# Attention stage: context query tiles interleaved with latent ones, with results addressed by place instead of by turn

A Trainium2 kernel in raw Bass, reviewed for correctness before it was run.

## The reference

~~~python
import math
import jax, jax.numpy as jnp
from jax import lax
import numpy as np
D_MODEL = 1024
BATCH = 1
SEQ = 512
DEPTH = 2
CTX_LEN = 256
GRID_W = 64
HA = 8
DH_A = 64
DV_A = 2 * DH_A
D_A = HA * DV_A
ROPE_BASE = 10000.0
Q_BLOCK = 128
F_GROUPS = 4
F_GROUP_W = 128
D_F = F_GROUPS * F_GROUP_W
HC = 8
HS_C = 64
D_C = HC * HS_C
LORA_W = 64
LORA_A = 64
LORA_G = 128
D_CS = 2 * D_C + 2 * LORA_W + 2 * LORA_A
D_CO = D_C + LORA_G
N_BRANCH = 3
D_FF = 2816
CONV_W = 3
LN_EPS = 1e-5
GN_EPS = HS_C * 1e-5
HEAD_NORM_EPS = 1e-5
IN_GROUPS = (('q', HA * 2 * DH_A), ('k', HA * 2 * DH_A), ('v', D_A), ('f', D_F),
             ('cs', D_CS), ('co', D_CO), ('gate', N_BRANCH * D_MODEL))
D_IN = 2 * HA * 2 * DH_A + D_A + D_F + D_CS + D_CO + N_BRANCH * D_MODEL
kernel_name = 'hybrid_diffattn_fnet_rwkv7_prefix_block'
def _ln_plain(x):
    xf = x.astype(jnp.float32)
    mu = jnp.mean(xf, axis=-1, keepdims=True)
    var = jnp.mean(jnp.square(xf - mu), axis=-1, keepdims=True)
    return ((xf - mu) * lax.rsqrt(var + LN_EPS)).astype(x.dtype)
def _layernorm(x, g, b):
    return _ln_plain(x) * g + b
def _modulate(x, shift, scale):
    return _ln_plain(x) * (1.0 + scale) + shift
def _in_proj(h, w_in, names=None):
    out, off = {}, 0
    for name, width in IN_GROUPS:
        if names is None or name in names:
            out[name] = h @ w_in[:, off:off + width]
        off += width
    return out
def _shift_prev(x):
    return jnp.pad(x, ((0, 0), (1, 0), (0, 0)))[:, :-1]
def _shift_next(x):
    return jnp.pad(x, ((0, 0), (0, 1), (0, 0)))[:, 1:]
def _token_shift(p, mu):
    return p + mu[0] * (_shift_prev(p) - p) + mu[1] * (_shift_next(p) - p)
def _dwconv3(x, w, b):
    return w[0] * _shift_prev(x) + w[1] * x + w[2] * _shift_next(x) + b
def _rope_angles(n_tokens):
    rows = n_tokens // GRID_W
    row = jnp.repeat(jnp.arange(rows), GRID_W).astype(jnp.float32)
    col = jnp.tile(jnp.arange(GRID_W), rows).astype(jnp.float32)
    n_freq = DH_A // 4
    inv = ROPE_BASE ** (-jnp.arange(n_freq, dtype=jnp.float32) / n_freq)
    ang = jnp.stack([row[:, None] * inv, col[:, None] * inv], axis=1)
    return jnp.cos(ang), jnp.sin(ang)
def _apply_rope(x, cos, sin):
    sh = x.shape
    xr = x.reshape(sh[:-1] + (2, 2, DH_A // 4))
    x1, x2 = xr[..., 0, :], xr[..., 1, :]
    c = cos[None, :, None, None].astype(x.dtype)
    s = sin[None, :, None, None].astype(x.dtype)
    return jnp.stack([x1 * c - x2 * s, x2 * c + x1 * s], axis=-2).reshape(sh)
def _diff_attend(parts, lam):
    scale = DH_A ** -0.5
    s = jnp.concatenate([jnp.einsum('bqhcd,bkhcd->bhcqk', q, k).astype(jnp.float32) for q, k, _ in parts], axis=-1) * scale
    p = jax.nn.softmax(s, axis=-1)
    a = (p[:, :, 0] - lam * p[:, :, 1]).astype(parts[0][2].dtype)
    out, off = None, 0
    for _, k, v in parts:
        n = k.shape[1]
        t = jnp.einsum('bhqk,bkhe->bqhe', a[..., off:off + n], v)
        out = t if out is None else out + t
        off += n
    return out
def _latent_diff_attn(q, k, v, kc, vc, cos, sin, lam):
    B, T = q.shape[:2]
    qr = _apply_rope(q, cos, sin)
    kr = _apply_rope(k, cos, sin)
    nb = T // Q_BLOCK
    def to_blocks(t):
        return jnp.moveaxis(t.reshape((B, nb, Q_BLOCK) + t.shape[2:]), 1, 0)
    def blk(qs):
        q_rot, q_plain = qs
        return _diff_attend([(q_rot, kr, v), (q_plain, kc, vc)], lam)
    o = lax.map(blk, (to_blocks(qr), to_blocks(q)))
    return jnp.moveaxis(o, 0, 1).reshape((B, T) + o.shape[3:])
def _diff_out(o, subln_g, lam_init):
    B, T = o.shape[:2]
    of = o.astype(jnp.float32)
    of = of * lax.rsqrt(jnp.mean(jnp.square(of), axis=-1, keepdims=True) + HEAD_NORM_EPS) * subln_g * (1.0 - lam_init)
    return of.reshape(B, T, D_A).astype(o.dtype)
def _fourier(pf):
    B, T, _ = pf.shape
    z = jnp.fft.fftn(pf.astype(jnp.float32).reshape(B, T, F_GROUPS, F_GROUP_W), axes=(1, 3), norm='ortho')
    return z.real.reshape(B, T, D_F).astype(pf.dtype)
def _heads(t):
    return t.reshape(t.shape[:-1] + (HC, HS_C))
def _l2norm_heads(t):
    th = _heads(t).astype(jnp.float32)
    th = th / jnp.maximum(jnp.sqrt(jnp.sum(jnp.square(th), axis=-1, keepdims=True)), 1e-12)
    return th.reshape(t.shape).astype(t.dtype)
def _two(t):
    return jnp.broadcast_to(t, (2,) + t.shape)
def _dir_stack(t):
    return _heads(jnp.stack([t[0], jnp.flip(t[1], axis=1)]))
def _wkv_scan(decay, kd, v, kk, b, s0, r=None):
    xs = [decay, kd, v, kk, b] + ([r] if r is not None else [])
    xs = tuple(jnp.moveaxis(t.astype(jnp.float32), 2, 0) for t in xs)
    def step(s, inp):
        w_t, k_t, v_t, kk_t, b_t = inp[:5]
        sk = jnp.einsum('dbhvk,dbhk->dbhv', s, kk_t)
        s = s * w_t[..., None, :] - sk[..., None] * b_t[..., None, :] + v_t[..., None] * k_t[..., None, :]
        y = jnp.einsum('dbhvk,dbhk->dbhv', s, inp[5]) if len(inp) == 6 else None
        return s, y
    s_fin, y = lax.scan(step, s0.astype(jnp.float32), xs)
    return s_fin, (None if y is None else jnp.moveaxis(y, 0, 2))
def _rwkv_state_inputs(cs, lp):
    B, T, _ = cs.shape
    k, v, wd, ad = jnp.split(cs, [D_C, 2 * D_C, 2 * D_C + 2 * LORA_W], axis=-1)
    wd = wd.reshape(B, T, 2, LORA_W)
    ad = ad.reshape(B, T, 2, LORA_A)
    wlog = -jax.nn.softplus(-(lp['w0'][:, None, None, :] + jnp.einsum('btdr,drc->dbtc', jnp.tanh(wd), lp['w2'])).astype(jnp.float32)) - 0.5
    decay = jnp.exp(-jnp.exp(wlog))
    a = jax.nn.sigmoid(lp['a0'][:, None, None, :] + jnp.einsum('btdr,drc->dbtc', ad, lp['a2']))
    kk = _l2norm_heads(k * lp['k_k'])
    kd = k * (1.0 + (a - 1.0) * lp['k_a'])
    b = kk * a
    return v, decay, kd, kk, b
def _rwkv_branch(cs, co, s0, lp, want_out):
    B, T, _ = cs.shape
    v, decay, kd, kk, b = _rwkv_state_inputs(cs, lp)
    scan_in = [_dir_stack(t) for t in (decay, kd, _two(v), _two(kk), b)]
    if not want_out:
        s_fin, _ = _wkv_scan(*scan_in, s0)
        return s_fin, None
    r, gd = jnp.split(co, [D_C], axis=-1)
    s_fin, y = _wkv_scan(*scan_in, s0, r=_dir_stack(_two(r)))
    y = y[0] + jnp.flip(y[1], axis=1)
    mu = jnp.mean(y, axis=-1, keepdims=True)
    var = jnp.mean(jnp.square(y - mu), axis=-1, keepdims=True)
    yn = (y - mu) * lax.rsqrt(var + GN_EPS) * _heads(lp['ln_w']) + _heads(lp['ln_b'])
    bonus = jnp.sum(_heads(r)[None] * _heads(kd) * lp['r_k'], axis=(0, -1))[..., None] * _heads(v)
    g = jax.nn.sigmoid(gd) @ lp['g2']
    return s_fin, (yn.astype(v.dtype) + bonus).reshape(B, T, D_C) * g
def _merge(gate_pre, o_a, o_f, o_c, lp):
    g = jax.nn.sigmoid(gate_pre).reshape(gate_pre.shape[:-1] + (N_BRANCH, D_MODEL))
    y = g[..., 0, :] * (o_a @ lp['w_pa']) + g[..., 1, :] * (o_f @ lp['w_pf']) + g[..., 2, :] * (o_c @ lp['w_pc'])
    return y @ lp['w_o']
def _ctx_mixer(hc, lp, lam, lam_init, want_out):
    B, L, _ = hc.shape
    P = _in_proj(hc, lp['w_in'], None if want_out else ('k', 'v', 'cs'))
    k = P['k'].reshape(B, L, HA, 2, DH_A)
    v = P['v'].reshape(B, L, HA, DV_A)
    cs = _token_shift(P['cs'], lp['mu'][:, :D_CS])
    s0 = jnp.zeros((2, B, HC, HS_C, HS_C), jnp.float32)
    if not want_out:
        s_fin, _ = _rwkv_branch(cs, None, s0, lp, False)
        return (k, v, s_fin), None
    co = _token_shift(P['co'], lp['mu'][:, D_CS:])
    s_fin, o_c = _rwkv_branch(cs, co, s0, lp, True)
    q = P['q'].reshape(B, L, HA, 2, DH_A)
    o_a = _diff_out(_diff_attend([(q, k, v)], lam), lp['subln'], lam_init)
    o_f = _fourier(P['f'])
    return (k, v, s_fin), _merge(P['gate'], o_a, o_f, o_c, lp)
def _latent_mixer(h, lp, lam, lam_init, cache, cos, sin):
    kc, vc, s_ctx = cache
    B, T, _ = h.shape
    P = _in_proj(h, lp['w_in'])
    q = P['q'].reshape(B, T, HA, 2, DH_A)
    k = P['k'].reshape(B, T, HA, 2, DH_A)
    v = P['v'].reshape(B, T, HA, DV_A)
    o_a = _diff_out(_latent_diff_attn(q, k, v, kc, vc, cos, sin, lam), lp['subln'], lam_init)
    o_f = _fourier(P['f'])
    cs = _token_shift(P['cs'], lp['mu'][:, :D_CS])
    co = _token_shift(P['co'], lp['mu'][:, D_CS:])
    _, o_c = _rwkv_branch(cs, co, s_ctx, lp, True)
    return _merge(P['gate'], o_a, o_f, o_c, lp)
def _conv_ffn(h, lp):
    u, g = jnp.split(h @ lp['ffn_up'], 2, axis=-1)
    g = _dwconv3(g, lp['ffn_conv'], lp['ffn_conv_b'])
    return (jax.nn.gelu(g, approximate=False) * u) @ lp['ffn_down']
def setup_inputs(seed: int = 0) -> dict:
    key = jax.random.key(seed)
    ks = iter(jax.random.split(key, 40))
    f32 = jnp.float32
    L, D = DEPTH, D_MODEL
    beta = (8.0 * DEPTH) ** -0.25
    def nrm(shape, scale):
        return scale * jax.random.normal(next(ks), shape, f32)
    def unif(shape, lo, hi):
        return jax.random.uniform(next(ks), shape, f32, lo, hi)
    return {
        'x': nrm((BATCH, SEQ, D), 1.0),
        'c': nrm((BATCH, D), 1.0),
        'ctx': nrm((BATCH, CTX_LEN, D), 1.0),
        'c_ctx': nrm((D,), 1.0),
        'ada_w': nrm((L, D, 6 * D), 0.5 * D ** -0.5),
        'ada_b': nrm((L, 6 * D), 0.01),
        'w_in': nrm((L, D, D_IN), D ** -0.5),
        'lam_qk': nrm((L, 4, DH_A), 0.1),
        'subln_g': 1.0 + nrm((L, DV_A), 0.02),
        'tshift_mu': unif((L, 2, D_CS + D_CO), 0.0, 0.5),
        'rw_w0': unif((L, 2, D_C), -5.0, 0.0),
        'rw_w2': nrm((L, 2, LORA_W, D_C), 0.5 * LORA_W ** -0.5),
        'rw_a0': nrm((L, 2, D_C), 0.5),
        'rw_a2': nrm((L, 2, LORA_A, D_C), 0.5 * LORA_A ** -0.5),
        'rw_g2': nrm((L, LORA_G, D_C), LORA_G ** -0.5),
        'rw_kk': 1.0 + nrm((L, D_C), 0.1),
        'rw_ka': 1.0 + nrm((L, D_C), 0.1),
        'rw_rk': nrm((L, HC, HS_C), 0.1),
        'rw_lnw': 1.0 + nrm((L, D_C), 0.02),
        'rw_lnb': nrm((L, D_C), 0.02),
        'w_pa': nrm((L, D_A, D), D_A ** -0.5),
        'w_pf': nrm((L, D_F, D), D_F ** -0.5),
        'w_pc': nrm((L, D_C, D), D_C ** -0.5),
        'w_o': nrm((L, D, D), beta * D ** -0.5),
        'ln1_g': 1.0 + nrm((L, D), 0.02),
        'ln1_b': nrm((L, D), 0.02),
        'ffn_up': nrm((L, D, 2 * D_FF), D ** -0.5),
        'ffn_conv': nrm((L, CONV_W, D_FF), CONV_W ** -0.5),
        'ffn_conv_b': nrm((L, D_FF), 0.02),
        'ffn_down': nrm((L, D_FF, D), beta * D_FF ** -0.5),
        'ln2_g': 1.0 + nrm((L, D), 0.02),
        'ln2_b': nrm((L, D), 0.02),
    }
def reference(x, c, ctx, c_ctx, ada_w, ada_b, w_in, lam_qk, subln_g, tshift_mu,
              rw_w0, rw_w2, rw_a0, rw_a2, rw_g2, rw_kk, rw_ka, rw_rk, rw_lnw, rw_lnb,
              w_pa, w_pf, w_pc, w_o, ln1_g, ln1_b, ffn_up, ffn_conv, ffn_conv_b, ffn_down,
              ln2_g, ln2_b):
    alpha = (2.0 * DEPTH) ** 0.25
    cos, sin = _rope_angles(x.shape[1])
    xc = ctx
    for i in range(DEPTH):
        last = i == DEPTH - 1
        lam_init = 0.8 - 0.6 * math.exp(-0.3 * i)
        lq = lam_qk[i].astype(jnp.float32)
        lam = jnp.exp(jnp.sum(lq[0] * lq[1])) - jnp.exp(jnp.sum(lq[2] * lq[3])) + lam_init
        lp = {'w_in': w_in[i], 'subln': subln_g[i], 'mu': tshift_mu[i],
              'w0': rw_w0[i], 'w2': rw_w2[i], 'a0': rw_a0[i], 'a2': rw_a2[i], 'g2': rw_g2[i],
              'k_k': rw_kk[i], 'k_a': rw_ka[i], 'r_k': rw_rk[i], 'ln_w': rw_lnw[i], 'ln_b': rw_lnb[i],
              'w_pa': w_pa[i], 'w_pf': w_pf[i], 'w_pc': w_pc[i], 'w_o': w_o[i],
              'ffn_up': ffn_up[i], 'ffn_conv': ffn_conv[i], 'ffn_conv_b': ffn_conv_b[i], 'ffn_down': ffn_down[i]}
        mod = [m[:, None, :] for m in jnp.split(jax.nn.silu(c) @ ada_w[i] + ada_b[i], 6, axis=-1)]
        mod_c = jnp.split(jax.nn.silu(c_ctx) @ ada_w[i] + ada_b[i], 6, axis=-1)
        cache, ctx_mix = _ctx_mixer(_modulate(xc, mod_c[0], mod_c[1]), lp, lam, lam_init, not last)
        lat_mix = _latent_mixer(_modulate(x, mod[0], mod[1]), lp, lam, lam_init, cache, cos, sin)
        x = _layernorm(alpha * x + mod[2] * lat_mix, ln1_g[i], ln1_b[i])
        x = _layernorm(alpha * x + mod[5] * _conv_ffn(_modulate(x, mod[3], mod[4]), lp), ln2_g[i], ln2_b[i])
        if not last:
            xc = _layernorm(alpha * xc + mod_c[2] * ctx_mix, ln1_g[i], ln1_b[i])
            xc = _layernorm(alpha * xc + mod_c[5] * _conv_ffn(_modulate(xc, mod_c[3], mod_c[4]), lp), ln2_g[i], ln2_b[i])
    return x
_drawn_inputs = setup_inputs
def setup_inputs(seed=0):
    import zlib
    import numpy as np
    out = dict(_drawn_inputs(seed))
    spreads = {}
    factors = {'ctx': 3.386,
     'ada_b': 8.0,
     'lam_qk': 8.0,
     'subln_g': 43.045,
     'rw_w2': 8.0,
     'rw_a0': 6.398,
     'rw_a2': 7.756,
     'rw_kk': 8.0,
     'rw_ka': 6.442,
     'rw_rk': 3.454,
     'rw_lnw': 64.0,
     'rw_lnb': 52.939,
     'ffn_conv_b': 21.412}
    for name, (base, spread) in spreads.items():
        noise = np.random.default_rng([zlib.crc32(name.encode()), seed]).standard_normal(out[name].shape)
        drawn = base * np.exp(spread * noise) if base else spread * noise
        out[name] = __import__('jax').numpy.asarray(drawn.astype(out[name].dtype))
    for name, factor in factors.items():
        out[name] = (out[name] * factor).astype(out[name].dtype)
    return out
~~~

## The kernel before

This version passed the check below.

Parts that the change does not touch are left out, as marked.

~~~python
import math
from contextlib import ExitStack, contextmanager
import numpy as np
import concourse.bass as bass
from concourse import mybir
F32 = mybir.dt.float32
I32 = mybir.dt.int32
F32R = mybir.dt.float32r
ALU = mybir.AluOpType
ACT = mybir.ActivationFunctionType
AX = mybir.AxisListType
P = 128
D_MODEL, SEQ, CTX_LEN, DEPTH, GRID_W = 1024, 512, 256, 2, 64
TOK = SEQ + CTX_LEN
KT = D_MODEL // P
LT, CT = SEQ // P, CTX_LEN // P
NT = LT + CT
HA, DH_A, DV = 8, 64, 128
F_GROUPS, F_GROUP_W = 4, 128
D_F = F_GROUPS * F_GROUP_W
HC, HS_C = 8, 64
D_C = HC * HS_C
CTILES = D_C // P
LORA_G = 128
D_CS = 2 * D_C + 4 * 64
D_CO = D_C + LORA_G
D_FF = 2816
FT = D_FF // P
LN_EPS, GN_EPS, HEAD_EPS = 1e-5, HS_C * 1e-5, 1e-5
ALPHA = (2.0 * DEPTH) ** 0.25
DECAY = math.exp(-0.5)
OFF_Q, OFF_K, OFF_V = 0, D_MODEL, 2 * D_MODEL
OFF_F = 3 * D_MODEL
OFF_C = OFF_F + D_F
OFF_G = OFF_C + D_CS + D_CO
C = 64
GCOL = CTILES * P
PA = dict(ada_b=0, mu0=48, mu1=63, w0=78, a0=86, kk=94, ka=98, rk=102, lnw=106, lnb=110, subln=114, end=115)
PB = dict(conv=0, conv_b=3 * FT, end=4 * FT)
R_K, R_V, R_W, R_A, R_R, R_G, R_KK, N_RAW = 0, 4, 8, 9, 10, 14, 15, 19
J_V, J_F, J_G, J_Q, J_K, N_PROJ = 0, 8, 12, 36, 44, 52
FILLERS = (((J_V, OFF_V, 4), (J_F, OFF_F, 2), (J_G, OFF_G, 2)),
           ((J_Q, OFF_Q, 2), (J_K, OFF_K, 2), (J_G + 4, OFF_G + 4 * P, 5)))
LEVELS = (1, 2, 4, 8, 16, 32)
# ... lines 45 to 80 left out
def stage(nc, done=None):
    sems = {}
    def sem(name):
        if name not in sems:
            sems[name] = nc.alloc_semaphore(nc.get_next_instruction_name() + "_" + name)
# ... lines 86 to 96 left out
def program(nc, A, out):
    with ExitStack() as top:
        def sb(scope, name, shape, dt=F32):
            return scope.enter_context(nc.sbuf_tensor(nc.get_next_instruction_name() + "_" + name, shape, dt))
        ps = top.enter_context(nc.psum_tensor("ps", [P, 4096], F32))
        bank = lambda b, n=512, o=0: ps[:, b * 512 + o:b * 512 + o + n]
        x_keep = nc.dram_tensor("x_keep", [P, NT, D_MODEL], F32).ap()
        raw_d = nc.dram_tensor("raw_d", [P, N_RAW, TOK], F32).ap()
        sg_d = nc.dram_tensor("sg_d", [P, 2, 2, CTILES, TOK], F32).ap()
        rot_d = nc.dram_tensor("rot_d", [2 * HA, P, SEQ], F32).ap()
        y_d = nc.dram_tensor("y_d", [P, 2, CTILES, TOK], F32).ap()
        rk_d = nc.dram_tensor("rk_d", [P, 2, CTILES, TOK], F32).ap()
        proj_d = nc.dram_tensor("proj_d", [N_PROJ, P, TOK], F32).ap()
# ... lines 110 to 115 left out
        mu_own = [sb(top, f"mu_own{l}", [P, 15]) for l in range(DEPTH)]
        nlam = [sb(top, f"nlam{l}", [P, 1]) for l in range(DEPTH)]
        subln = [sb(top, f"subln{l}", [P, 1]) for l in range(DEPTH)]
        mods = [sb(top, f"mod{l}", [P, 48, 2]) for l in range(DEPTH)]
# ... lines 120 to 161 left out
        with ExitStack() as sc, stage(nc) as (block, sem):
# ... lines 163 to 186 left out
            def _(sp):
# ... lines 188 to 193 left out
                for t in range(NT):
                    sp.dma_start(x[:, t, :], x_src[t // LT][:, t % LT, :]).then_inc(sem(f"x_in{t}"), 16)
                for dst, at, n, src in row_src[len(row_src) // DEPTH:]:
                    sp.dma_start(dst[at:at + n, :], src).then_inc(sem("rows1_in"), 16)
# ... lines 198 to 231 left out
            def _(dve):
# ... lines 233 to 257 left out
                for l in range(DEPTH):
                    lam_init = 0.8 - 0.6 * math.exp(-0.3 * l)
                    a = pa[l]
                    dve.tensor_scalar(subln[l][:, :], a[:, PA["subln"]:PA["subln"] + 1], 1.0 - lam_init, None, ALU.mult)
                    dve.tensor_tensor(nlam[l][:, :], lexp[:, l, 1:2], lexp[:, l, 0:1], ALU.subtract).then_inc(sem("half"), 1)
                    dve.tensor_tensor(mu_own[l][:, :], a[:, PA["mu0"]:PA["mu0"] + 15], a[:, PA["mu1"]:PA["mu1"] + 15],
                                      ALU.add).then_inc(sem("half"), 1)
                    dve.wait_ge(sem("half"), 2 * l + 2)
                    dve.tensor_scalar(nlam[l][:, :], nlam[l][:, :], -lam_init, None, ALU.add)
                    dve.tensor_scalar(mu_own[l][:, :], mu_own[l][:, :], -1.0, 1.0, ALU.mult, ALU.add)
        def weight_rings(sc, n_raw, n_split):
# ... lines 269 to 298 left out
        def norm(sc, block, sem, l, i_shift, i_scale, nt, h, xn, hf, rings):
            ctx = nt - LT
            n_tok = nt * P
            mv = sb(sc, "mean_var", [P, NT, 2])
# ... lines 303 to 309 left out
            def _(dve):
# ... lines 311 to 315 left out
                dve.wait_ge(sem("n_std"), 1)
                dve.reciprocal(rs[:, 0:nt], rs[:, 0:nt]).then_inc(sem("n_rstd"), 1)
                dve.wait_ge(sem("n_rstd"), 1)
                dve.scalar_tensor_tensor(nb[:, 0:nt], mv[:, 0:nt, 0], -1.0, rs[:, 0:nt], ALU.mult, ALU.mult).then_inc(sem("n_nb"), 1)
# ... lines 320 to 357 left out
        BOTH = ((0, SEQ), (SEQ, CTX_LEN))
        LAT = ((0, SEQ),)
        def rwkv_inputs(l, h, rings, last):
            mains = (R_W, R_A, 0, 1, 2, 3, R_G, 10, 11, 12, 13, 4, 5, 6, 7)
            N = len(mains)
            LORA = {p: i for i, p in enumerate((*range(6, 14), *range(19, 27)))}
            SUMS = {p: t for t, p in enumerate(range(14, 18))}
            SPREAD = {p: t for t, p in enumerate((27, 28, 29, 30))}
            with ExitStack() as s2, stage(nc) as (block, sem):
# ... lines 367 to 546 left out
                def _(dve):
# ... lines 548 to 550 left out
                    for n in range(N):
# ... lines 552 to 565 left out
                        if n == 9:
                            dve.wait_ge(sem("norm"), 1)
                            dve.tensor_scalar(inv[:, :], inv[:, :], 1e-12, None, ALU.max).then_inc(sem("inv"), 1)
                            dve.wait_ge(sem("inv"), 1)
                            dve.reciprocal(inv[:, :], inv[:, :]).then_inc(sem("inv"), 1)
                        if n == 11 and ada:
                            ada_add(dve, sem, 0, 0, 1, 7)
# ... lines 573 to 579 left out
        def rwkv_scan(l, s2, h, rings, o_w, last):
            G = [P, GCOL]
# ... lines 582 to 585 left out
            S = [sb(s2, f"S{i}", G) for i in range(3)]
            PC = sb(s2, "PC", [P, 2, 2, 2, CTILES])
# ... lines 588 to 605 left out
            N_G = NT
            at = [(SEQ, SEQ + P), (SEQ + P, SEQ)] + [(g * P, SEQ - P - g * P) for g in range(LT)]
            want = [not last] * CT + [True] * LT
            n_fm = [6 if w else 5 for w in want]
            n_pr = [6 if w else 4 for w in want]
# ... lines 611 to 641 left out
            HT = [(hh, t) for t in range(CTILES) for hh in range(2)]
# ... lines 643 to 647 left out
            with stage(nc) as (block, sem):
# ... lines 649 to 940 left out
                def _(act):
# ... lines 942 to 970 left out
                    def decays(g, d):
                        n = 4 * (2 * g + d)
                        act.wait_ge(sem("sums"), 3 * (2 * g + d) + 3)
                        act.activation(Lx[:, :], Lx[:, :], ACT.Exp, scale=-DECAY).then_inc(sem("exp"), 1)
                        if g:
                            act.wait_ge(sem("pmm"), before(n_pr, g - 1, d) + n_pr[g - 1])
                        act.activation(EN[d][:, :], L[:, :], ACT.Exp, scale=DECAY).then_inc(sem("exp"), 1)
                        last_t = C - 1 if d == 0 else 0
                        for q in range(2):
                            i = chunk_of(d, q)
                            act.activation(PC[:, g % 2, q, d, :], g3(L[:, :])[:, :, i * C + last_t], ACT.Exp, scale=-DECAY)
                        act.activation(Lr[d][:, :], Lr[d][:, :], ACT.Exp, scale=-DECAY).then_inc(sem("exp"), 1)
                        act.wait_ge(sem("exp"), n + 3)
                        act.activation(L[:, :], L[:, :], ACT.Exp, scale=-DECAY).then_inc(sem("exp"), 1)
                    copy_pieces(0, "first", some=slice(0, 2))
                    decays(0, 0)
# ... lines 987 to 1024 left out
                def _(dve):
                    def sums(g, d):
# ... lines 1027 to 1030 left out
                        if n:
                            dve.wait_ge(sem("fm"), before(n_fm, g, d))
                            dve.wait_ge(sem("exp"), 4 * n)
                        dve.tensor_tensor_scan(L[:, rev], reset[:, :], sg[d][:, rev], 0.0, ALU.mult, ALU.add).then_inc(sem("sums"), 1)
                        dve.wait_ge(sem("sums"), 3 * n + 1)
# ... lines 1036 to 1048 left out
                    def scaled(g, d):
                        n, R = 2 * g + d, rI[g % 2]
                        dve.wait_ge(sem("exp"), 4 * n + 1)
                        dve.wait_ge(sem("b"), n + 1)
                        dve.tensor_tensor(Kt[d][:, :], kkI[d][:, :], Lx[:, :], ALU.mult).then_inc(sem("fm"), 1)
                        dve.wait_ge(sem("exp"), 4 * n + 2)
                        dve.tensor_tensor(Bh[d][:, :], a[d][:, :], EN[d][:, :], ALU.mult).then_inc(sem("fm"), 1)
                        dve.wait_ge(sem("kd"), 2 * n + 2)
                        dve.tensor_tensor(EN[d][:, :], kd[d][:, :], EN[d][:, :], ALU.mult).then_inc(sem("fm"), 1)
                        dve.wait_ge(sem("exp"), 4 * n + 3)
                        dve.tensor_tensor(Bp[d][:, :], a[d][:, :], Lr[d][:, :], ALU.mult).then_inc(sem("fm"), 1)
                        dve.tensor_tensor(Lr[d][:, :], kd[d][:, :], Lr[d][:, :], ALU.mult).then_inc(sem("fm"), 1)
                        if want[g]:
                            dve.wait_ge(sem("exp"), 4 * n + 4)
                            dve.wait_ge(sem(f"r{d}"), 16 * (sum(want[:g]) + 1))
                            dve.wait_ge(sem("fm"), before(n_fm, g, d) + 4)
# ... lines 1065 to 1075 left out
                    for g in range(N_G):
# ... lines 1077 to 1124 left out
                        for q in range(2):
                            S_q, S_n = state_of(g, q), state_of(g, q + 1)
                            if q:
                                dve.wait_ge(sem("S"), 2 * g + q)
                            else:
                                dve.wait_ge(sem("exp"), 8 * g + 8)
                                if g == 0:
                                    dve.wait_ge(sem("zero"), 1)
                                else:
                                    dve.wait_ge(sem("S"), 2 * g)
                            if g and want[g - 1]:
                                dve.wait_ge(sem("YRmm"), y_before(g))
                            dve.tensor_tensor(S_n[:, :].rearrange("p (g v) -> p g v", v=C),
                                              S_q[:, :].rearrange("p (g v) -> p g v", v=C),
                                              bc(PC[:, g % 2, q].rearrange("p d t -> p (d t)"), C, 2), ALU.mult).then_inc(sem("SP"), 1)
                            dve.wait_ge(sem("Umm"), 2 * g + q + 1)
                            if q == 0:
                                dve.wait_ge(sem("W2"), 4 * g + 4)
                            dve.tensor_tensor(U[q][:, :].rearrange("p (b c) -> p b c", b=2), half(0),
                                              W2s[q][:, :].rearrange("p (b c) -> p b c", b=2), ALU.add).then_inc(sem("U"), 1)
                            dve.wait_ge(sem("Smm"), 2 * g + q + 1)
                            dve.wait_ge(sem("SP"), 2 * g + q + 1)
                            s_n = S_n[:, :].rearrange("p (b c) -> p b c", b=2)
                            dve.tensor_tensor(s_n, s_n, half(2), ALU.add).then_inc(sem("S"), 1)
                            if q == 0 and g + 1 < N_G:
                                scaled(g + 1, 1)
                        if want_y:
                            for d in range(2):
                                dve.wait_ge(sem("YUmm"), y_before(g) + d + 1)
                                dve.wait_ge(sem("YR"), y_before(g) + d + 1)
                                y = yo[d][:, :].rearrange("p (t i c) -> p t i c", t=CTILES, i=2)
                                dve.tensor_tensor(y, y, half(2 * d).rearrange("p i (t c) -> p t i c", t=CTILES), ALU.add).then_inc(sem("Ysum"), 1)
        def attention(l, oq, sm, ss, rings, last):
            nq = LT if last else NT
            q_seqs = LAT if last else BOTH
            q_tok = SEQ if last else TOK
            units = [(j, u) for j in range(HA) for u in range(nq)]
            N = len(units)
            score = lambda n, c, w, o=0: ps[:, ((2 * n + c) % 3) * 1024 + o:((2 * n + c) % 3) * 1024 + o + w]
            aT_ps = lambda a, b: ps[:, 3072 + a:3072 + b]
            o_ps = bank(7, P, 384)
            n_keys = lambda u: TOK if u < LT else CTX_LEN
            k_tiles = lambda u: range(NT) if u < LT else range(LT, NT)
            with ExitStack() as sc, stage(nc) as (block, sem):
                qp = sb(sc, "q_plain", [P, 2, TOK])
                kp = sb(sc, "k_plain", [P, 2, CTX_LEN])
                vp = sb(sc, "v_fm", [P, 2, TOK])
                qr = sb(sc, "q_rot", [P, 2, SEQ])
                kr = sb(sc, "k_rot", [P, 2, SEQ])
                vt = sb(sc, "v_tm", [P, 2, NT, P])
                E = sb(sc, "E", [P, 3, 2, TOK])
                mx = sb(sc, "mx", [P, 3, 2])
                rec = sb(sc, "rec", [P, 3])
                ratio = sb(sc, "ratio", [P, 3])
                at = sb(sc, "a_T", [P, 2, TOK])
                sq = sb(sc, "o_sq", [P, 2, NT, P])
                @block.sync
                def _(sp):
                    src = A["w_pa"][l].rearrange("(k p) n -> p k n", p=P)
                    for j in range(HA):
                        if j >= 2:
                            sp.wait_ge(sem("s1_mm"), (j - 1) * nq)
                            sp.wait_ge(sem("v_mm"), j - 1)
                        sp.dma_start(kr[:, j % 2, :], rot_d[HA + j]).then_inc(sem(f"kr_in{j % 2}"), 16)
                        sp.dma_start(qr[:, j % 2, :], rot_d[j]).then_inc(sem(f"qr_in{j % 2}"), 16)
                        sp.dma_start(kp[:, j % 2, :], proj_d[J_K + j, :, SEQ:TOK]).then_inc(sem(f"k_in{j % 2}"), 16)
                        sp.dma_start(qp[:, j % 2, 0:q_tok], proj_d[J_Q + j, :, 0:q_tok]).then_inc(sem(f"q_in{j % 2}"), 16)
                        sp.dma_start(vp[:, j % 2, :], proj_d[J_V + j]).then_inc(sem(f"v_in{j % 2}"), 16)
                        if 1 <= j < 4:
                            load_weights(sp, sem, rings, j - 1, src[:, :, (j - 1) * P:j * P])
                    sp.wait_ge(sem("w_in2"), 16)
                @block.tensor
                def _(pe):
# ... lines 1198 to 1204 left out
                    def ready(n):
                        j, u = units[n]
                        if u == 0:
                            pe.wait_ge(sem(f"qr_in{j % 2}"), 16 * (j // 2 + 1))
# ... lines 1209 to 1211 left out
                    def scores(pair):
# ... lines 1213 to 1216 left out
                        for n, c in pair:
                            j, u = units[n]
                            if u < LT:
                                pe.matmul(score(n, c, SEQ), qr[half(c), j % 2, u * P:(u + 1) * P], kr[half(c), j % 2, :],
                                          start=True, stop=True)
                        for n, c in pair:
                            j, u = units[n]
                            pe.matmul(score(n, c, CTX_LEN, SEQ if u < LT else 0), qp[half(c), j % 2, u * P:(u + 1) * P],
                                      kp[half(c), j % 2, :], start=True, stop=True).then_inc(sem(f"s{c}_mm"), 1)
                    def turn(n, n_v):
                        j, u = units[n]
                        pe.wait_ge(sem("a"), n + 1)
                        pe.wait_ge(sem("vt"), n_v)
                        if n:
                            pe.wait_ge(sem("aT"), n)
                        for i in range(len(k_tiles(u))):
                            if i == 4 and n:
                                pe.wait_ge(sem("o_read"), n)
                            m = pe.transpose(aT_ps(i * P, (i + 1) * P), E[:, n % 3, 1, i * P:(i + 1) * P], ident[:, :])
                        m.then_inc(sem("aT_mm"), 1)
                    def values(n, n_v):
                        j, u = units[n]
                        kts = k_tiles(u)
                        pe.wait_ge(sem("aT"), n + 1)
                        pe.wait_ge(sem("vt"), n_v)
                        if n:
                            pe.wait_ge(sem("o_read"), n)
                        for i, kt in enumerate(kts):
                            m = pe.matmul(o_ps, at[:, n % 2, i * P:(i + 1) * P], vt[:, j % 2, kt, :],
                                          start=i == 0, stop=i == len(kts) - 1)
                        m.then_inc(sem("o"), 1)
                    scores(((0, 0),))
                    v_turn(0, 0)
                    scores(((0, 1), (1, 0)))
                    n_v = 1
                    for n, (j, u) in enumerate(units):
                        if n + 1 < N:
                            pe.wait_ge(sem("exp0"), n + 1)
                            pe.wait_ge(sem("exp1"), n + 1)
                            scores(((n + 1, 1), (n + 2, 0)) if n + 2 < N else ((n + 1, 1),))
                        if n:
                            values(n - 1, n_v)
                        turn(n, n_v)
                        if u == 1 and j + 1 < HA:
                            v_turn(j + 1, n + 1)
                            n_v += 1
                    values(N - 1, n_v)
                @block.scalar
                def _(act):
                    def v_copy(j):
                        act.wait_ge(sem("v_mm"), j + 1)
                        act.activation(vt[:, j % 2, :, :].rearrange("p t d -> p (t d)"), aT_ps(0, TOK), ACT.Copy).then_inc(sem("vt"), 1)
                    def soft(n, c):
                        w = n_keys(units[n][1])
                        if n >= 3 and c == 0:
                            act.wait_ge(sem("aT_mm"), n - 2)
                        act.wait_ge(sem(f"max{c}"), n + 1)
                        act.activation(E[:, n % 3, c, 0:w], score(n, c, w), ACT.Exp, bias=mx[:, n % 3, c:c + 1],
                                       accum_out=sm[:, n, c:c + 1]).then_inc(sem(f"exp{c}"), 1)
                    soft(0, 0)
                    v_copy(0)
                    soft(0, 1)
                    soft(1, 0)
                    for n, (j, u) in enumerate(units):
                        w = n_keys(u)
                        if n + 1 < N:
                            soft(n + 1, 1)
                        act.wait_ge(sem("aT_mm"), n + 1)
                        if n >= 2:
                            act.wait_ge(sem("o"), n - 1)
                        act.activation(at[:, n % 2, 0:w], aT_ps(0, w), ACT.Copy).then_inc(sem("aT"), 1)
                        if n + 2 < N:
                            soft(n + 2, 0)
                        if u == 1 and j + 1 < HA:
                            v_copy(j + 1)
                        if u == 2 and 1 <= j < 3:
                            split_hi(act, sem, rings, j - 1)
                @block.gpsimd
                def _(pool):
                    for j in range(HA):
                        if j >= 2:
                            pool.wait_ge(sem("ss"), j - 1)
                        for u in range(nq):
                            pool.wait_ge(sem("o_read"), j * nq + u + 1)
                            o = oq[:, j * nq + u, :]
                            m = pool.tensor_tensor(sq[:, j % 2, u, :], o, o, ALU.mult)
                        m.then_inc(sem("sq"), 1)
                        if 2 <= j < 4:
                            split_lo(pool, sem, rings, j - 2)
                @block.vector
                def _(dve):
                    def maximum(n, c):
                        w = n_keys(units[n][1])
                        if n >= 3 and c == 0:
                            dve.wait_ge(sem("exp1"), n - 2)
                        dve.wait_ge(sem(f"s{c}_mm"), n + 1)
                        dve.tensor_reduce(mx[:, n % 3, c:c + 1], score(n, c, w), AX.X, ALU.max, negate=True).then_inc(sem(f"max{c}"), 1)
                    def combine(n):
                        w = n_keys(units[n][1])
                        dve.wait_ge(sem("exp0"), n + 1)
                        dve.wait_ge(sem("exp1"), n + 1)
                        dve.reciprocal(rec[:, n % 3:n % 3 + 1], sm[:, n, 1:2]).then_inc(sem("rec"), 1)
                        dve.wait_ge(sem("rec"), n + 1)
                        dve.scalar_tensor_tensor(ratio[:, n % 3:n % 3 + 1], sm[:, n, 0:1], nlam[l][:, :], rec[:, n % 3:n % 3 + 1],
                                                 ALU.mult, ALU.mult).then_inc(sem("ratio"), 1)
                        dve.wait_ge(sem("ratio"), n + 1)
                        dve.scalar_tensor_tensor(E[:, n % 3, 1, 0:w], E[:, n % 3, 1, 0:w], ratio[:, n % 3:n % 3 + 1], E[:, n % 3, 0, 0:w],
                                                 ALU.mult, ALU.add).then_inc(sem("a"), 1)
                    def square_sums(j):
                        dve.wait_ge(sem("sq"), j + 1)
                        dve.reduce_sum(ss[:, j * nq:(j + 1) * nq], sq[:, j % 2, 0:nq, :], AX.X).then_inc(sem("ss"), 1)
                    def o_copy(n):
                        dve.wait_ge(sem("o"), n + 1)
                        dve.tensor_copy(oq[:, n, :], o_ps).then_inc(sem("o_read"), 1)
                    maximum(0, 0)
                    maximum(0, 1)
                    maximum(1, 0)
                    for n, (j, u) in enumerate(units):
                        combine(n)
                        if n + 1 < N:
                            maximum(n + 1, 1)
                        if n:
                            o_copy(n - 1)
                        if n + 2 < N:
                            maximum(n + 2, 0)
                        if u == 2 and j:
                            square_sums(j - 1)
                    o_copy(N - 1)
                    square_sums(HA - 1)
        def merge_pa(l, oq, sm, ss, oc, y, rings, last):
            seqs = LAT if last else BOTH
            n_tok = SEQ if last else TOK
            nq = n_tok // P
            MEAN = {4 * t + 3: t for t in range(CTILES)}
            BONUS = {4 * t + 4: t for t in range(CTILES)}
            VAR = {4 * t + 5: t for t in range(CTILES)}
            GATE = {4 * t + 6: t for t in range(CTILES)}
            ADD = {4 * t + 8: t for t in range(CTILES)}
            with ExitStack() as sc, stage(nc) as (block, sem):
                pair = sb(sc, "o_hi", [P, HA, TOK], F32R), sb(sc, "o_lo", [P, HA, TOK], F32R)
                gt = sb(sc, "gate", [P, 3, TOK])
                g2 = sb(sc, "g2", [P, D_C])
                gd = sb(sc, "g_lora", [P, TOK])
                yd = sb(sc, "y_dirs", [P, 2, 2, TOK])
                rkd = sb(sc, "rk_dirs", [P, 2, 2, TOK])
                vf = sb(sc, "v", [P, 2, TOK])
                yc = sb(sc, "yc", [P, 2, TOK])
                sq = sb(sc, "ysq", [P, TOK])
                gs = sb(sc, "gs", [P, 2, TOK])
                rr = sb(sc, "head_rstd", [P, HA * nq])
                head = lambda j: oq[:, j * nq:(j + 1) * nq, :]
                pT = lambda j: ps[:, 1024 * (1 + j % 3):1024 * (1 + j % 3) + n_tok]
                whi, wlo = (lambda j, i=i: rings[i][:, j % 2] for i in (1, 2))
                src = A["w_pa"][l].rearrange("(k p) n -> p k n", p=P)
                after = A["w_pc"][l].rearrange("(k p) n -> p k n", p=P)
                p_of = lambda j: ps[:, (j % 2) * 1024:(j % 2) * 1024 + n_tok]
                pA, pB = ps[:, 2048:2048 + n_tok], ps[:, 3072:3072 + n_tok]
                col = lambda name, t: pa[l][:, PA[name] + t:PA[name] + t + 1]
                @block.sync
# ... lines 1376 to 1412 left out
                def _(pe):
# ... lines 1414 to 1441 left out
                    def turn(k):
                        pe.wait_ge(sem("h_on"), k + 1)
                        for u in range(nq):
                            m = pe.transpose(pT(k)[:, u * P:(u + 1) * P], oq[:, k * nq + u, :], ident[:, :])
                        m.then_inc(sem("h_T"), 1)
                    for k in range(3):
                        turn(k)
                    for j in range(KT):
# ... lines 1450 to 1452 left out
                        for i, ks in enumerate((range(0, 3), range(3, 6), range(6, 8))):
                            for k in ks:
                                if j == 0:
                                    pe.wait_ge(sem("o_lo"), k + 1)
                                m = fm_product(pe, p_of(j), (whi(j), wlo(j)), pair, (k,), HA, seqs)
                                if j == 0 and k + 3 < HA:
                                    turn(k + 3)
                            if i == 2:
# ... lines 1461 to 1463 left out
                def _(act):
# ... lines 1465 to 1485 left out
                    def split(j):
                        kt = HA if j < KT else CTILES
                        if j > 2:
                            act.wait_ge(sem(f"w_in{j % 3}"), 16 * (j // 3))
# ... lines 1490 to 1492 left out
                    act.activation(rr[:, :], rr[:, :], ACT.Sqrt).then_inc(sem("h_std"), 1)
                    for k in range(HA):
                        act.wait_ge(sem("h_T"), k + 1)
                        act.activation(pair[0][:, k, 0:n_tok], pT(k), ACT.Copy, scale=subln[l][:, :]).then_inc(sem("o_hi"), 1)
# ... lines 1497 to 1507 left out
                def _(dve):
                    def beside(p):
# ... lines 1510 to 1529 left out
                        if p in GATE:
                            t = GATE[p]
                            dve.wait_ge(sem("std"), t + 1)
                            dve.reciprocal(sq[:, 0:n_tok], sq[:, 0:n_tok]).then_inc(sem("rec"), 1)
                            dve.wait_ge(sem("rec"), t + 1)
                            c = yc[:, t % 2, 0:n_tok]
                            dve.tensor_tensor(c, c, sq[:, 0:n_tok], ALU.mult).then_inc(sem("yn"), 1)
                    def even(k):
                        dve.tensor_tensor(head(k), head(k), bc(rr[:, k * nq:(k + 1) * nq], P, 2), ALU.mult).then_inc(sem("h_on"), 1)
                    dve.scalar_tensor_tensor(rr[:, :], sm[:, :, 0], HEAD_EPS, sm[:, :, 0], ALU.mult, ALU.mult).then_inc(sem("h_eps"), 1)
                    dve.wait_ge(sem("h_eps"), 1)
                    dve.scalar_tensor_tensor(rr[:, :], ss[:, :], 1.0 / DV, rr[:, :], ALU.mult, ALU.add).then_inc(sem("h_ms"), 1)
                    dve.wait_ge(sem("h_std"), 1)
                    dve.reciprocal(rr[:, :], rr[:, :]).then_inc(sem("h_rec"), 1)
                    dve.wait_ge(sem("h_rec"), 1)
                    even(0)
                    even(1)
                    for k in range(HA):
                        if k + 2 < HA:
                            even(k + 2)
                        dve.wait_ge(sem("o_hi"), k + 1)
# ... lines 1551 to 1560 left out
                def _(pool):
# ... lines 1562 to 1573 left out
                    def split(j):
                        kt = HA if j < KT else CTILES
                        pool.wait_ge(sem("w_hi"), j - 1)
                        pool.tensor_tensor(wlo(j)[:, 0:kt, :], rings[0][:, j % 3, 0:kt, :], whi(j)[:, 0:kt, :].bitcast(F32),
# ... lines 1578 to 1589 left out
        def close(l, oc, y, rings, last):
# ... lines 1591 to 1595 left out
            N, M = len(slots), 2 * KT
# ... lines 1597 to 1600 left out
            FINAL = N - KT // 2
            KEPT = F_GROUPS * n_tok // (KT * P)
# ... lines 1603 to 1605 left out
            with ExitStack() as s2, stage(nc) as (block, sem):
# ... lines 1607 to 1621 left out
                with ExitStack() as s3:
                    ocp = [sb(s3, f"oc_{i}", [P, CTILES, n_tok], F32R) for i in ("hi", "lo")]
                    dw = sb(s3, "dft_w", [P, 2 * P])
                    dl = sb(s3, "dft_lat", [P, 2, LT, SEQ])
                    dc = sb(s3, "dft_ctx", [P, 2, CT, CTX_LEN])
                yp = [sb(s2, f"y_{i}", [P, KT, n_tok], F32R) for i in ("lo", "hi")][::-1]
# ... lines 1628 to 1672 left out
                def _(pe):
                    def transform(step):
# ... lines 1675 to 1684 left out
                        else:
# ... lines 1686 to 1688 left out
                            if j:
                                pe.wait_ge(sem("of_lo"), j)
                            for i in range(2 * LT):
                                m = pe.matmul(bank(6), z[:, j % 2, i % LT, (i // LT) * P:(i // LT + 1) * P], dl[:, i // LT, i % LT, :],
                                              start=i == 0, stop=i == 2 * LT - 1)
                            if not last:
                                for i in range(2 * CT):
                                    m = pe.matmul(bank(7, 256), z[:, j % 2, LT + i % CT, (i // CT) * P:(i // CT + 1) * P], dc[:, i // CT, i % CT, :],
                                                  start=i == 0, stop=i == 2 * CT - 1)
                            m.then_inc(sem("ofmm"), 1)
# ... lines 1699 to 1798 left out
                def _(dve):
# ... lines 1800 to 1813 left out
                    def projected(c, t):
# ... lines 1815 to 1819 left out
                        if i >= 2:
                            dve.wait_ge(sem("z2"), i - 1)
                        dve.tensor_tensor(part[:, i % 2, :], o_of(c, t), gate[:, t // LT, cols], ALU.mult).then_inc(sem("z1"), 1)
                        dve.wait_ge(sem("z1"), i + 1)
                        dve.scalar_tensor_tensor(x[:, t, cols], x[:, t, cols], ALPHA, part[:, i % 2, :], ALU.mult, ALU.add).then_inc(sem("z2"), 1)
# ... lines 1825 to 1832 left out
                    def scaled(t):
                        dve.wait_ge(sem("std"), t + 1)
                        dve.reciprocal(rs[:, t:t + 1], rs[:, t:t + 1]).then_inc(sem("rstd"), 1)
                        dve.wait_ge(sem("rstd"), t + 1)
                        dve.wait_ge(sem("xg"), t + 1)
# ... lines 1838 to 1881 left out
        def ffn(l, h, last):
# ... lines 1883 to 1885 left out
            CH = 8
            chunks = [range(j, min(j + CH, FT)) for j in range(0, FT, CH)]
            LC = len(chunks) - 1
# ... lines 1889 to 1901 left out
            N = len(slots)
            KL = len(chunks[LC]) // 2
            FINAL = N - 2 * KL
# ... lines 1905 to 1929 left out
            with ExitStack() as s2, stage(nc) as (block, sem):
# ... lines 1931 to 2097 left out
                def _(dve):
                    def gated(cn, t):
# ... lines 2100 to 2107 left out
                        if i >= 2:
                            dve.wait_ge(sem("z2"), i - 1)
                        dve.tensor_tensor(part[:, i % 2, :], pt_of(cn, t), gate[:, t // LT, c], ALU.mult).then_inc(sem("z1"), 1)
                        dve.wait_ge(sem("z1"), i + 1)
                        if cn[0] == 0:
# ... lines 2113 to 2125 left out
                    def scaled(t):
                        dve.wait_ge(sem("std"), t + 1)
                        dve.reciprocal(rs[:, t:t + 1], rs[:, t:t + 1]).then_inc(sem("rstd"), 1)
                        dve.wait_ge(sem("rstd"), t + 1)
                        dve.wait_ge(sem("xg"), t + 1)
# ... lines 2131 to 2175 left out
        for l in range(DEPTH):
            last = l == DEPTH - 1
            with ExitStack() as sc:
# ... lines 2179 to 2187 left out
                with ExitStack() as s2:
                    n_heads = HA * (LT if last else NT)
                    oq = x[:, :, :].rearrange("p t d -> p (t d)")[:, 0:n_heads * P].rearrange("p (n d) -> p n d", d=P)
                    sm = sb(s2, "sm", [P, n_heads, 2])
                    ss = sb(s2, "ss", [P, n_heads])
                    attention(l, oq, sm, ss, rings, last)
                    merge_pa(l, oq, sm, ss, oc, y, rings, last)
                close(l, oc, y, rings, last)
            with ExitStack() as sc:
                ffn(l, activation_pair(sc), last)
_INS = ["x", "c", "ctx", "c_ctx", "ada_w", "ada_b", "w_in", "lam_qk", "subln_g", "tshift_mu", "rw_w0", "rw_w2", "rw_a0",
        "rw_a2", "rw_g2", "rw_kk", "rw_ka", "rw_rk", "rw_lnw", "rw_lnb", "w_pa", "w_pf", "w_pc", "w_o", "ln1_g", "ln1_b",
        "ffn_up", "ffn_conv", "ffn_conv_b", "ffn_down", "ln2_g", "ln2_b"]
def kernel(**inputs):
# ... lines 2202 to 2207 left out
    for name, a in [(n, inputs[n]) for n in _INS] + list(tables().items()):
        a = _np.ascontiguousarray(a)
        arrays[f"in_{name}"] = a
        aps[name] = nc.dram_tensor(f"in_{name}", a.shape, _mybir.dt.from_np(a.dtype), kind="ExternalInput").ap()
    out = nc.dram_tensor("out_0", (1, SEQ, D_MODEL), _mybir.dt.float32, kind="ExternalOutput").ap()
# ... lines 2213 to 2216 left out
~~~

## The change

In the layer that also attends for the context, the query tiles of each head are now visited in the order `(0, LT, 1, 2, LT + 1, 3)`, so the short 256-key context units sit between the long 768-key latent ones and even out the engines' load. The pipeline still counts turns with `n`. Statistics and outputs are stored through `place(n)`, so `sm`, `ss` and `oq` keep the layout that `merge_pa` reads. Side jobs once tied to a tile number (`v_turn`, `v_copy`, `split_hi`, `square_sums`) are now tied to the turn within the head through `n % nq`.

~~~diff
--- before.py
+++ after.py
@@ -1157,10 +1157,12 @@
         def attention(l, oq, sm, ss, rings, last):
             nq = LT if last else NT
             q_seqs = LAT if last else BOTH
             q_tok = SEQ if last else TOK
-            units = [(j, u) for j in range(HA) for u in range(nq)]
+            order = range(nq) if last else (0, LT, 1, 2, LT + 1, 3)
+            units = [(j, u) for j in range(HA) for u in order]
             N = len(units)
+            place = lambda n: units[n][0] * nq + units[n][1]
             score = lambda n, c, w, o=0: ps[:, ((2 * n + c) % 3) * 1024 + o:((2 * n + c) % 3) * 1024 + o + w]
             aT_ps = lambda a, b: ps[:, 3072 + a:3072 + b]
             o_ps = bank(7, P, 384)
             n_keys = lambda u: TOK if u < LT else CTX_LEN
@@ -1256,9 +1258,9 @@
                             scores(((n + 1, 1), (n + 2, 0)) if n + 2 < N else ((n + 1, 1),))
                         if n:
                             values(n - 1, n_v)
                         turn(n, n_v)
-                        if u == 1 and j + 1 < HA:
+                        if n % nq == 1 and j + 1 < HA:
                             v_turn(j + 1, n + 1)
                             n_v += 1
                     values(N - 1, n_v)
                 @block.scalar
@@ -1271,9 +1273,9 @@
                         if n >= 3 and c == 0:
                             act.wait_ge(sem("aT_mm"), n - 2)
                         act.wait_ge(sem(f"max{c}"), n + 1)
                         act.activation(E[:, n % 3, c, 0:w], score(n, c, w), ACT.Exp, bias=mx[:, n % 3, c:c + 1],
-                                       accum_out=sm[:, n, c:c + 1]).then_inc(sem(f"exp{c}"), 1)
+                                       accum_out=sm[:, place(n), c:c + 1]).then_inc(sem(f"exp{c}"), 1)
                     soft(0, 0)
                     v_copy(0)
                     soft(0, 1)
                     soft(1, 0)
@@ -1286,19 +1288,19 @@
                             act.wait_ge(sem("o"), n - 1)
                         act.activation(at[:, n % 2, 0:w], aT_ps(0, w), ACT.Copy).then_inc(sem("aT"), 1)
                         if n + 2 < N:
                             soft(n + 2, 0)
-                        if u == 1 and j + 1 < HA:
+                        if n % nq == 1 and j + 1 < HA:
                             v_copy(j + 1)
-                        if u == 2 and 1 <= j < 3:
+                        if n % nq == 2 and 1 <= j < 3:
                             split_hi(act, sem, rings, j - 1)
                 @block.gpsimd
                 def _(pool):
                     for j in range(HA):
                         if j >= 2:
                             pool.wait_ge(sem("ss"), j - 1)
-                        for u in range(nq):
-                            pool.wait_ge(sem("o_read"), j * nq + u + 1)
+                        for i, u in enumerate(order):
+                            pool.wait_ge(sem("o_read"), j * nq + i + 1)
                             o = oq[:, j * nq + u, :]
                             m = pool.tensor_tensor(sq[:, j % 2, u, :], o, o, ALU.mult)
                         m.then_inc(sem("sq"), 1)
                         if 2 <= j < 4:
@@ -1314,11 +1316,11 @@
                     def combine(n):
                         w = n_keys(units[n][1])
                         dve.wait_ge(sem("exp0"), n + 1)
                         dve.wait_ge(sem("exp1"), n + 1)
-                        dve.reciprocal(rec[:, n % 3:n % 3 + 1], sm[:, n, 1:2]).then_inc(sem("rec"), 1)
+                        dve.reciprocal(rec[:, n % 3:n % 3 + 1], sm[:, place(n), 1:2]).then_inc(sem("rec"), 1)
                         dve.wait_ge(sem("rec"), n + 1)
-                        dve.scalar_tensor_tensor(ratio[:, n % 3:n % 3 + 1], sm[:, n, 0:1], nlam[l][:, :], rec[:, n % 3:n % 3 + 1],
+                        dve.scalar_tensor_tensor(ratio[:, n % 3:n % 3 + 1], sm[:, place(n), 0:1], nlam[l][:, :], rec[:, n % 3:n % 3 + 1],
                                                  ALU.mult, ALU.mult).then_inc(sem("ratio"), 1)
                         dve.wait_ge(sem("ratio"), n + 1)
                         dve.scalar_tensor_tensor(E[:, n % 3, 1, 0:w], E[:, n % 3, 1, 0:w], ratio[:, n % 3:n % 3 + 1], E[:, n % 3, 0, 0:w],
                                                  ALU.mult, ALU.add).then_inc(sem("a"), 1)
@@ -1326,9 +1328,9 @@
                         dve.wait_ge(sem("sq"), j + 1)
                         dve.reduce_sum(ss[:, j * nq:(j + 1) * nq], sq[:, j % 2, 0:nq, :], AX.X).then_inc(sem("ss"), 1)
                     def o_copy(n):
                         dve.wait_ge(sem("o"), n + 1)
-                        dve.tensor_copy(oq[:, n, :], o_ps).then_inc(sem("o_read"), 1)
+                        dve.tensor_copy(oq[:, place(n), :], o_ps).then_inc(sem("o_read"), 1)
                     maximum(0, 0)
                     maximum(0, 1)
                     maximum(1, 0)
                     for n, (j, u) in enumerate(units):
@@ -1338,9 +1340,9 @@
                         if n:
                             o_copy(n - 1)
                         if n + 2 < N:
                             maximum(n + 2, 0)
-                        if u == 2 and j:
+                        if n % nq == 2 and j:
                             square_sums(j - 1)
                     o_copy(N - 1)
                     square_sums(HA - 1)
         def merge_pa(l, oq, sm, ss, oc, y, rings, last):
~~~

## The check

The check is the build for the chip, then a run in the instruction-level simulator with its race detector on. The run must end, and the outputs must be finite and agree with the reference within bounds. The ways it can end:

A. it passes
B. a data race: two accesses to the same memory (SBUF, PSUM or DRAM) that nothing orders, a PSUM bank conflict among them
C. a semaphore race: a wait that different increments can meet, or an increment or clear that is not ordered with a wait and can change what the wait sees
D. deadlock or hang: instructions wait on each other for ever, whether the build finds the cycle, the simulator stops, or the run times out
E. NaN or inf turns up in an output or on the way
F. wrong values: finite, but they differ from the reference by more than the check allows
G. a read of memory that was never written or still holds another tile's data, or an access out of bounds
H. the build refuses the kernel: no space, an operand or instruction that the hardware rules do not allow, or a check of the builder such as low-precision accumulation
I. the chip stops the program with an error

## The review, before the run

With LT = 4 and nq = 6, layer 0 runs u = 0, 4, 1, 2, 5, 3 for each head. Layer 1 uses `range(4)` and is unchanged in effect.

**Checked and found safe**
- Addressing: `sm[:, place(n), ...]` is written in `soft` and read in `combine` with the same index. `oq[:, place(n), :]` and `sq[:, j % 2, u, :]` keep tile order, so `ss` and `merge_pa` see the old layout.
- Pool: `o_read` reaches j*nq+i+1 when turn i of head j is copied, and Pool then reads `oq[j*nq+u]` with u = order[i]. These match.
- DMA reuse: `s1_mm >= (j-1)*nq` and `v_mm >= j-1` count whole heads. u == 0 is still the first turn, so `ready` waits in time.
- Score regions: (n+1,1) and (n+2,0) reuse the regions of (n,0) and (n,1), after `exp0` and `exp1` reach n+1. Width does not matter.
- `E`: slot n%3 is refilled after `aT_mm >= n-2`. Context units use only columns 0:256, and `k_tiles` gives two tiles, so nothing stale is read.
- `at` waits for `o >= n-1`. `vt` slot (j+1)%2 is refilled after values(j*nq-1), because `v_turn` follows it on PE.
- Deadlock: no engine's sequence of jobs per turn changed. Turn 2 still carries `square_sums` and `split_hi`.
- Numerics are unchanged for each unit.

**PSUM bank 7, the least trusted place**
`aT_ps(0, TOK)` is columns 3072..3839: bank 6 plus columns 0..255 of bank 7. `o_ps = bank(7, P, 384)` is columns 384..511 of bank 7. The bytes are disjoint but the bank and partitions are shared. The Trainium skill's PSUM page says PE writing while VectorE reads one bank and quadrant is a collision even at disjoint columns.

For a transposed tile the guard is in `turn`: `if i == 4 and n: pe.wait_ge(sem("o_read"), n)`. It fires only when a unit has more than four key tiles. `v_turn` writes all six V tiles, two of them in bank 7. Before the change it followed u == 1, a latent unit, whose `turn(n)` had already waited for `o_read >= n`.

Now `n % nq == 1` is u = LT, a context unit. `len(k_tiles(u))` is 2, so i never reaches 4 and the wait is skipped.

At n = 1, PE runs values(0), turn(1) with two tiles, then v_turn(1, 2). VectorE runs combine(1), maximum(2,1), o_copy(0). What PE has waited for:
- values(0) has no `o_read` wait; in later heads values(n-1) gives only `o_read >= n-1`.
- `a >= n+1` proves combine(n), which precedes o_copy(n-1) on VectorE.
- The argument n+1 passed to `v_turn` suggests a wait on `aT >= n+1`. That proves soft(n+1,1) and hence maximum(n+1,1), which also precedes o_copy(n-1).

None of these reaches o_copy(n-1). Its read of bank 7 is unordered against V tiles 4 and 5, for j = 0..6 in layer 0. The ACT read in `v_copy` is covered, because soft(n+2,0) needs maximum(n+2,0), which follows o_copy(n-1).

In time the copy probably finishes first: ACT must still run an Exp and the aT copy before `v_turn` starts. That is timing, not a semaphore, and a detector based on ordering will report it.

The doubt is that the body of `v_turn` is not shown. An `o_read` wait there would close the hole. Its single count argument, and the fact that the old order made such a wait redundant, argue against one. The repair is `pe.wait_ge(sem("o_read"), n)` before that `v_turn`.

Chances: A 27%, B 63%, C 2%, D 2%, E 1%, F 2%, G 1%, H 1%, I 1%.

Forecast: B

## The result

The version failed with a data race.

~~~text
PsumBankConflict: PSUM bank conflict (core 0): PE WRITE(ps) and the earlier DVE READ(ps) both use PSUM bank 7, partitions 0-31, and nothing orders them: the earlier instruction is DVE instruction #558 and engine PE is only synchronized with DVE instructions through #557. Two engines may not access one 2048-byte PSUM bank within the same 32-partition quadrant at the same time, reads included and whether or not their bytes overlap (here partitions 0-127 on DVE and 0-127 on PE): the bank is one single-ported RAM per partition and the hardware does not arbitrate. On trn2 the NEFF runs to completion and NRT reports TRAINIUM_NC_ERROR_TYPE_PSUM_COLLISION (NRT_EXEC_COMPLETED_WITH_ERR, code 1004), a colliding read can return corrupted data and a colliding Activation or DVE write is mostly dropped; measured for every pairing of a PE write, an Activation read or write and a DVE read or write in one block, clean across quadrants and across banks. Order the two with a semaphore wait, or put them on different banks. (neuron-cc's scheduler fences such pairs, in a pass concourse does not run; Tile serializes the accesses to each PSUM bank.)
Prior Instruction I-15213 : DVE TensorCopy wait:S[I-13594_o]>=1 out=[dt.float32@I-49_x_set:[[6144, 128], [1, 128]]] in=[dt.float32@ps_set+3968:[[4096, 128], [1, 128]]]  update:S[I-13615_o_read]++1
Current Instruction I-13606 :  PE Matmult out=[dt.float32@ps_set+3584:[[4096, 128], [1, 128]]] in=[dt.float32@I-50_ident_set:[[128, 128], [1, 128]], dt.float32@I-13459_v_fm_set+1280:[[1536, 128], [1, 128]]] start_tensor_calc=True stop_tensor_calc=True is_transpose=True tile_size=(128, 128) tile_position=(0, 0) 
  Fi
~~~

## The repair

A later version passed the same check. Against the failing version:

~~~diff
--- before.py
+++ after.py
@@ -1195,18 +1195,19 @@
                         if 1 <= j < 4:
                             load_weights(sp, sem, rings, j - 1, src[:, :, (j - 1) * P:j * P])
                     sp.wait_ge(sem("w_in2"), 16)
                 @block.tensor
                 def _(pe):
                     def v_turn(j, n_turned):
                         pe.wait_ge(sem(f"v_in{j % 2}"), 16 * (j // 2 + 1))
                         if n_turned:
                             pe.wait_ge(sem("aT"), n_turned)
+                            pe.wait_ge(sem("o_read"), n_turned - 1)
                         for t in range(NT):
                             m = pe.transpose(aT_ps(t * P, (t + 1) * P), vp[:, j % 2, t * P:(t + 1) * P], ident[:, :])
                         m.then_inc(sem("v_mm"), 1)
                     def ready(n):
                         j, u = units[n]
                         if u == 0:
                             pe.wait_ge(sem(f"qr_in{j % 2}"), 16 * (j // 2 + 1))
                             pe.wait_ge(sem(f"kr_in{j % 2}"), 16 * (j // 2 + 1))
                             pe.wait_ge(sem(f"q_in{j % 2}"), 16 * (j // 2 + 1))
~~~

## Why

**The fault.** The change moves the V transpose of the next head behind a context unit. It keeps no ordering between VectorE's read of `o_ps` and PE's write into the same bank.

`aT_ps(0, TOK)` covers columns 3072..3839 of `ps`, so key tiles 4 and 5 fall in bank 7, which starts at 3584. `o_ps = bank(7, P, 384)` covers columns 3968..4095 of that bank. The bytes are disjoint, but the bank and partitions are shared.

The line that kept PE's transposes off bank 7 until the previous output was copied is in `turn`: `if i == 4 and n:` followed by `pe.wait_ge(sem("o_read"), n)`. It acts only for a unit with more than four key tiles. `v_turn` held no such wait, as the context lines of the repair show.

- Before the change, `v_turn` followed `u == 1`, a latent unit with six tiles. Its `turn` had already waited for `o_read`.
- After `order = ... (0, LT, 1, 2, LT + 1, 3)` and `if n % nq == 1`, `v_turn` follows `u = LT`. `k_tiles` then gives two tiles, so `i` never reaches 4.

**How the message comes about.**
- The PE instruction writes at `ps_set+3584` = 3072 + 4·128, so t = 4.
- Its input `v_fm_set+1280` is 768 + 512, so j % 2 = 1 and again t = 4.
- The VectorE instruction reads `ps_set+3968`, waits for `o` >= 1 and writes `x_set` at offset 0. That is `o_copy(0)`, with `place(0) = 0`.
- `o_copy(0)` runs on trip n = 1 of the VectorE loop. The matching PE event on trip n = 1 is `v_turn(1, 2)`.

On trip 1 VectorE runs `combine(1)`, `maximum(2, 1)`, then `o_copy(0)`. PE's strongest proof about VectorE is `aT >= 2` inside `v_turn`. ScalarE increments `aT` after `soft(2, 1)`, which waited for `max1 >= 3`, the increment of `maximum(2, 1)`. That is the instruction just before `o_copy(0)`, which fits the tool's "only synchronized with DVE instructions through #557" against #558.

Layer 1 has `order = range(nq)`, so its turn 1 is still a latent unit with the wait. By the same count, the later heads of layer 0 have the same hole at each `v_turn(j + 1, n + 1)` up to j = 6. The report shows only one conflict.

**The repair.** It is one line in `v_turn`: `pe.wait_ge(sem("o_read"), n_turned - 1)`. For `v_turn(j + 1, n + 1)` this demands `o_read >= n`, so `o_copy(n - 1)` has completed before any V tile is written. The increment sits on the `tensor_copy` itself, so this is a real ordering and a cure. The line stands under `if n_turned:`, so `v_turn(0, 0)` is not affected.

It adds no cycle. `o_copy(n - 1)` needs `values(n - 1)`, which PE issues earlier on the same trip. The `maximum(n + 1, 1)` in front of it needs scores that PE also issued earlier on that trip. The later version passed the same check. The rest of the diff is context.

**Not settled.** The run shows missing order. It does not show whether the copy and the transpose would ever overlap in time.

## On a chip

It could do harm if the two accesses overlap: the Trainium skill's "PSUM — Partial Sum Buffer" page measures a TensorE write against a VectorE read of one bank and quadrant as `PSUM_COLLISION`, with status 1004 and mostly wrong data for the reader, disjoint columns included. By the code, an Exp and the `aT` copy on ScalarE must finish after `maximum(2, 1)` before `v_turn` starts, so the copy of 128 columns would probably be done first. That is timing only, and it was not run on a chip.

## The review in hindsight

The review was right, in letter, buffer and trip. The deciding step was to ask what the old condition `u == 1` implied beyond its place in the head: a six-tile unit, whose `turn` passes `i == 4` and waits for `o_read`. It then listed what PE had proved by turn 1 and saw that `a` and `aT` stop at instructions in front of `o_copy(n - 1)`. The tool's #557 against #558 agrees with that list.

It inferred the body of `v_turn` from its count argument and from the redundancy of an `o_read` wait under the old order, and kept 27% for a pass on that ground. The repair's context lines show that no such wait was there. The fix it proposed, `pe.wait_ge(sem("o_read"), n)` before `v_turn`, has the same count as the repair's `n_turned - 1`. No real flaw.

## What to carry to other kernels

When a change reorders work units of different sizes, list the waits that sit under a size condition, such as `i == 4` in a tile loop, and find which later steps relied on them without waiting themselves. A step moved behind a unit too short to meet the condition loses that wait, even when every counter still counts turns correctly. In PSUM, check such steps by bank and quadrant rather than by bytes, since accesses to disjoint columns of one bank and quadrant can still collide. For each pair, write down the last instruction of the other engine that the waits prove complete, and compare it with the one that reads or writes the bank.
